# A change to a kernel

A Trainium2 kernel in raw Bass. Each change is traced through the code before it is run; then its result is given, and at the end why.

## The inputs

From the reference program:

~~~python
D_MODEL = 1024
BATCH = 1
SEQ = 256
DEPTH = 2
CHUNK = 64
N_MIXERS = 2
N_SSM_LAYERS = (DEPTH + N_MIXERS - 1) // N_MIXERS
N_ATTN_LAYERS = DEPTH // N_MIXERS
SSM_GROUP = 16
SSM_GROUPS = D_MODEL // SSM_GROUP
SSM_STATE = 64
DT_MIN = 1e-3
DT_MAX = 1e-1
DIFF_HEAD_DIM = 64
DIFF_HEADS = D_MODEL // (2 * DIFF_HEAD_DIM)
V_HEAD_DIM = 2 * DIFF_HEAD_DIM
ROPE_THETA = 10000.0
Q_BLOCK = 128
N_EXPERT_GROUPS = 4
EXPERTS_PER_GROUP = 8
TOP_K = 2
D_EXPERT = D_MODEL // 4
EPS = 1e-6
kernel_name = "hybrid_s5_diffattn_hiermoe_stream"
_drawn_inputs = setup_inputs
def setup_inputs(seed: int = 0) -> dict:
    key = jax.random.key(seed)
    ks = jax.random.split(key, 32)
    f32 = jnp.float32
    def nrm(k, shape, scale):
        return jax.random.normal(k, shape, f32) * scale
    NA, NB, L = N_SSM_LAYERS, N_ATTN_LAYERS, DEPTH
    G, P, HG = SSM_GROUPS, SSM_STATE, SSM_GROUP
    NG, NE, F = N_EXPERT_GROUPS, EXPERTS_PER_GROUP, D_EXPERT
    D = D_MODEL
    n_idx = jnp.arange(P, dtype=f32)
    return {
        'x': nrm(ks[0], (BATCH, SEQ, D), 1.0),
        'norm_mix_g': 1.0 + nrm(ks[1], (L, D), 0.02),
        'norm_ffn_g': 1.0 + nrm(ks[2], (L, D), 0.02),
        'final_norm_g': 1.0 + nrm(ks[3], (D,), 0.02),
        'ssm_w_in': nrm(ks[4], (NA, D, D), D ** -0.5),
        'ssm_lam_re': -0.5 + nrm(ks[5], (NA, G, P), 0.01),
        'ssm_lam_im': math.pi * n_idx + nrm(ks[6], (NA, G, P), 0.01),
        'ssm_log_dt': jax.random.uniform(ks[7], (NA, G), f32, math.log(DT_MIN), math.log(DT_MAX)),
        'ssm_b_re': nrm(ks[8], (NA, G, P, HG), (0.5 / HG) ** 0.5),
        'ssm_b_im': nrm(ks[9], (NA, G, P, HG), (0.5 / HG) ** 0.5),
        'ssm_c_re': nrm(ks[10], (NA, G, HG, P), (0.5 / P) ** 0.5),
        'ssm_c_im': nrm(ks[11], (NA, G, HG, P), (0.5 / P) ** 0.5),
        'ssm_d': nrm(ks[12], (NA, D), 1.0),
        'ssm_w_glu': nrm(ks[13], (NA, D, 2 * D), D ** -0.5),
        'attn_w_qkv': nrm(ks[14], (NB, D, 3 * D), D ** -0.5),
        'attn_lambda_q1': nrm(ks[15], (NB, DIFF_HEAD_DIM), 0.1),
        'attn_lambda_k1': nrm(ks[16], (NB, DIFF_HEAD_DIM), 0.1),
        'attn_lambda_q2': nrm(ks[17], (NB, DIFF_HEAD_DIM), 0.1),
        'attn_lambda_k2': nrm(ks[18], (NB, DIFF_HEAD_DIM), 0.1),
        'attn_subln_g': 1.0 + nrm(ks[19], (NB, V_HEAD_DIM), 0.02),
        'attn_w_o': nrm(ks[20], (NB, D, D), D ** -0.5),
        'moe_w_router_group': nrm(ks[21], (L, D, NG), D ** -0.5),
        'moe_b_router_group': nrm(ks[22], (L, NG), 0.01),
        'moe_w_router_expert': nrm(ks[23], (L, D, NG, NE), D ** -0.5),
        'moe_b_router_expert': nrm(ks[24], (L, NG, NE), 0.01),
        'moe_w_gate': nrm(ks[25], (L, NG, NE, D, F), D ** -0.5),
        'moe_w_up': nrm(ks[26], (L, NG, NE, D, F), D ** -0.5),
        'moe_w_down': nrm(ks[27], (L, NG, NE, F, D), F ** -0.5),
    }
def setup_inputs(seed=0):
    import zlib
    import numpy as np
    out = dict(_drawn_inputs(seed))
    spreads = {}
    factors = {'final_norm_g': 3.013, 'ssm_lam_re': 8.0, 'attn_subln_g': 3.108}
    for name, (base, spread) in spreads.items():
        noise = np.random.default_rng([zlib.crc32(name.encode()), seed]).standard_normal(out[name].shape)
        drawn = base * np.exp(spread * noise) if base else spread * noise
        out[name] = __import__('jax').numpy.asarray(drawn.astype(out[name].dtype))
    for name, factor in factors.items():
        out[name] = (out[name] * factor).astype(out[name].dtype)
    return out
~~~

## The kernel

This version passes the check below. Parts that the changes do not touch are left out, as marked.

~~~python
import math
from contextlib import ExitStack
import numpy as np
import concourse.bass as bass
from concourse import mybir
F32 = mybir.dt.float32
I32 = mybir.dt.int32
BF16 = mybir.dt.bfloat16
ALU = mybir.AluOpType
ACT = mybir.ActivationFunctionType
AX = mybir.AxisListType
P = 128
D = 1024
T = 256
TT = T // P
KD = D // P
EPS = 1e-6
SB = 4
M = T // SB
PAIRS = 32
PC = 32
OCT = 8
# ... lines 23 to 25 left out
NG, NE, FE = 4, 8, 256
E = NG * NE
# ... lines 28 to 31 left out
UNIT = 4096
UNITS = 6
NO = -1.0e30
C_ID = 0
# ... lines 36 to 44 left out
def constants():
# ... lines 46 to 54 left out
    cos, sin = np.cos(ang).astype(np.float32), np.sin(ang).astype(np.float32)
# ... lines 56 to 62 left out
def spread(ap, axis, n):
    a = ap.unsqueeze(axis)
    shape = list(a.shape)
    shape[axis] = n
    return a.to_broadcast(shape)
def build(nc, a, out):
    with ExitStack() as ctx:
# ... lines 70 to 72 left out
        def sem(name):
            return ctx.enter_context(nc.semaphore(name))
        ring = sb("ring", [P, UNITS, UNIT])
        x = sb("x", [P, TT, D])
        xr = sb("xr", [P, TT, KD, P])
        hT = sb("hT", [P, KD, T])
        gains = sb("gains", [P, 2, D])
        con = sb("con", [P, C_N])
        wr = sb("wr", [P, 2, KD, NG + E])
        rb = sb("rb", [P, 2, NG + E])
        small = sb("small", [P, 64])
        cum = [sb(f"cum{l}", [P, 17], I32) for l in range(2)]
        work = sb("work", [P, 18560])
        ps = ctx.enter_context(nc.psum_tensor("ps", [P, 8, 512], F32))
        ident = con[:, C_ID:C_ID + P]
        before = con[:, C_BEFORE:C_BEFORE + P]
        ones = con[:, C_ONES:C_ONES + P]
        def part(off, n):
# ... lines 91 to 116 stand in the diff
        W1T = pre[:, 2048:4096].rearrange("p (i r c) -> p i r c", i=2, r=OCT)
        Bn = pre[:, 4096:5120].rearrange("p (i r c) -> p i r c", i=2, r=PAIRS)
        Bb = pre[:, 5120:6144].rearrange("p (i r c) -> p i r c", i=2, r=PAIRS)
        Cn = pre[:, 6144:7168].rearrange("p (i c s) -> p i c s", i=2, c=KD)
        Cc = pre[:, 7168:8192].rearrange("p (i r c) -> p i r c", i=2, r=PAIRS)
# ... lines 122 to 131 stand in the diff
        o += 1024
        sel = part(o, 128).bitcast(BF16).rearrange("p (a s) -> p a s", a=TT)
        o += 128
        scw = part(o, 256).rearrange("p (a s) -> p a s", a=TT)
        o += 256
        sil = part(o, 256)
# ... lines 138 to 184 left out
        s_con, s_x, s_lam, s_bc, s_router, s_gain0, s_gain, s_att, s_wo = (
            sem(n) for n in ("con_in", "x_in", "lam_in", "bc_in", "router_in", "gain0_in", "gain_in", "att_in", "wo_in"))
        landed = [sem(f"landed{u}") for u in range(UNITS)]
        used = [sem(f"used{u}") for u in range(UNITS)]
        out_done = sem("out_done")
        dstep, pstep = sem("dve_steps"), sem("pool_steps")
        squares, var_ready, root_ready, normed = (sem(n) for n in ("squares", "var_ready", "root_ready", "normed"))
        hT_psum, hT_ready = sem("hT_psum"), sem("hT_ready")
        mixed = sem("mixed")
# ... lines 194 to 205 stand in the diff
        logits_done, gate_sub, gate_exp, mask_ready, pos_done, cum_ready = (
            sem(n) for n in ("logits_done", "gate_sub", "gate_exp", "mask_ready", "pos_done", "cum_ready"))
        sel_built, sel_ready, sw_turned, sw_ready, gathered, xg_ready = (
            sem(n) for n in ("sel_built", "sel_ready", "sw_turned", "sw_ready", "gathered", "xg_ready"))
        hidT_kept, down_ready, back_ready = sem("hidT_kept"), sem("down_ready"), sem("back_ready")
        gu_done, sil_ready, hid_ready, hid_turned, down_done, y_ready, scattered, x_added = (
            sem(n) for n in ("gu_done", "sil_ready", "hid_ready", "hid_turned", "down_done",
                             "y_ready", "scattered", "x_added"))
        qkv_done, qkv_kept, v_kept, qk_turned, qkT_ready = (
            sem(n) for n in ("qkv_done", "qkv_kept", "v_kept", "qk_turned", "qkT_ready"))
        lam_sum, lam_exp = sem("lam_sum"), sem("lam_exp")
        scores_done, peak_ready, exp_ready, att_ready, att_turned, attT_ready, av_done = (
            sem(n) for n in ("scores_done", "peak_ready", "exp_ready", "att_ready", "att_turned", "attT_ready", "av_done"))
        osq, ovar, oroot, o_ready, o_turned, oT_ready, wo_done = (
            sem(n) for n in ("osq", "ovar", "oroot", "o_ready", "o_turned", "oT_ready", "wo_done"))
        final_ready = sem("final_ready")
        win = [ring[:, u, :].rearrange("p (k n) -> p k n", k=KD) for u in range(UNITS)]
        gu = [ring[:, u, :].rearrange("p (e g k f) -> p e g k f", e=QE, g=2, k=2) for u in range(4)]
        dn = [ring[:, 4 + u, :].rearrange("p (e n) -> p e n", e=QE) for u in range(2)]
        def qround(l, q):
            return l * (NQ + 1) + 1 + q
        MOST = 2 * MAXPASS * NQ
        def passes_of(eng, l, q):
            return (eng.value_load(cum[l][0:1, bass.ds(q + NQ, 1)], min_val=0, max_val=MOST),
# ... lines 230 to 258 stand in the diff
                    w = a[name][l].rearrange("g e r c -> (g e) (r c)")
                    return w[bass.ds(q * QE, QE), :]
                base = l + 1 + before_q
                for u in range(4):
                    sp.wait_ge(used[u], base)
                    for g, name in enumerate(("moe_w_gate", "moe_w_up")):
                        src = experts(name).rearrange("e (p n) -> p e n", p=P)[:, :, 512 * u:512 * u + 512]
                        sp.dma_start(gu[u][:, :, g, :, :].rearrange("p e k f -> p e (k f)"), src).then_inc(landed[u], 16)
                for u in range(2):
                    sp.wait_ge(used[4 + u], base)
                    src = experts("moe_w_down").rearrange("e (k p n) -> p k e n", k=2, p=P)
                    for half in range(2):
                        sp.dma_start(dn[u][:, 2 * half:2 * half + 2, :],
                                     src[:, u, 2 * half:2 * half + 2, :]).then_inc(landed[4 + u], 16)
            for l in range(2):
                before_q = 0 if l == 0 else total
                quartet(l, 0)
                if l == 0:
                    sp.wait_ge(g_ready, 64)
                    sp.wait_ge(mixed, 4)
                    sp.dma_start(wo, a["attn_w_o"][0].rearrange("(k p) n -> p k n", p=P)).then_inc(s_wo, 16)
                sp.wait_ge(cum_ready, l + 1)
# ... lines 281 to 284 left out
                if l == 0:
                    for u in range(UNITS):
                        sp.wait_ge(used[u], total + 1)
                        columns(u, a["attn_w_qkv"][0], 512 * u, True)
            for tt in range(TT):
                sp.wait_ge(final_ready, tt + 1)
                sp.dma_start(out[0, tt * P:(tt + 1) * P, :], xr[:, tt, :, :].rearrange("p k q -> p (k q)")).then_inc(out_done, 16)
            sp.wait_ge(out_done, 32)
        @block.gpsimd
        def _(pool):
            def gain(i, src):
                pool.dma_start(gains[:, i % 2, :], src.partition_broadcast(P)).then_inc(s_gain, 16)
            def pool_link(ins, n):
# ... lines 298 to 312 stand in the diff
                pw = lambda i: spread(Pw[:, i, 1:5, pr].rearrange("p j r -> p r j"), 3, 16)
                cc = lambda i: spread(Cc[:, i, pr, :], 2, SB)
                for i in range(2):
                    pool.tensor_tensor(v4(t3), pw(0 if i == 0 else 2), cc(0), ALU.mult).then_inc(pstep, 1)
                    pool_link(pool.tensor_tensor(v4(t4), pw(1 if i == 0 else 0), cc(1), ALU.mult), n + 2)
                    for g in range(2):
                        h = slice(64 * g, 64 * g + 64)
                        dst = W2[h, i, pr, :].rearrange("p r (s c) -> p r s c", s=SB)[:, :, :, 16 * g:16 * g + 16]
                        ins = pool.tensor_tensor(dst, v4(t3)[h], v4(t4)[h], ALU.subtract)
                        if g == 0:
                            ins.then_inc(pstep, 1)
# ... lines 324 to 329 stand in the diff
                    pool.tensor_tensor(xr[:], xr[:], parts[i], ALU.subtract).then_inc(rest_ready, 1)
            split(0)
            for i, g in ((2, a["norm_mix_g"][1]), (3, a["norm_ffn_g"][1]), (4, a["final_norm_g"])):
                pool.wait_ge(s_gain, 16 * (i - 1))
                pool.wait_ge(normed, 2 * (i - 1))
                if i == 4:
# ... lines 336 to 338 left out
            pool.wait_ge(s_gain, 64)
        @block.scalar
        def _(act):
            def dma(dst, src, s):
                act.dma_start(dst, src).then_inc(s, 16)
            dma(lam[:, 0, :], a["ssm_lam_re"][0].rearrange("(r g) p -> r (g p)", g=2), s_lam)
# ... lines 345 to 358 stand in the diff
                                   accum_out=small[:, 8 + tt:9 + tt]).then_inc(squares, 1)
                act.wait_ge(var_ready, i + 1)
                act.activation(small[:, 12:14], small[:, 10:12], ACT.Sqrt).then_inc(root_ready, 1)
                if i < 4:
                    act.wait_ge(hT_psum, i + 1)
                    for b in range(4):
                        act.copy(hT[:, 2 * b:2 * b + 2, :].rearrange("p k t -> p (k t)"), ps[:, b, :]).then_inc(hT_ready, 1)
            act.wait_ge(s_x, 16)
            norm(0)
            act.wait_ge(s_lam, 64)
            act.activation(small[0:32, 2:4], small[0:32, 0:2], ACT.Exp).then_inc(dt_ready, 1)
            act.wait_ge(er_ready, 1)
            act.activation(lam[:, 4, :], lam[:, 2, :], ACT.Exp).then_inc(sin_ready, 1)
            act.wait_ge(arg_ready, 1)
            act.activation(lam[:, 5, :], lam[:, 5, :], ACT.Sin).then_inc(sin_ready, 1)
            act.activation(lam[:, 6, :], lam[:, 6, :], ACT.Sin).then_inc(sin_ready, 1)
# ... lines 375 to 410 stand in the diff
                    quad, s = n // 4, n % 4
                    src = ps[32 * s:32 * s + 32, b, :].rearrange("p (c a m) -> p c a m", c=2, a=4)[:, :, quad, :]
                    dst = gT[32 * quad:32 * quad + 32, 2 * b:2 * b + 2, :].rearrange("p c (m s) -> p c m s", s=SB)[:, :, :, s]
                    act.activation(dst, src, ACT.Gelu_apprx_tanh).then_inc(g_ready, 1)
            for n in range(4):
# ... lines 416 to 419 left out
            def moe(l):
                act.wait_ge(logits_turned, l + 1)
                act.copy(lgT[0:NG + E, :], ps[0:NG + E, 4, 0:T]).then_inc(logits_kept, 1)
                act.copy(parts[0], xr[:]).then_inc(part_ready, 1)
# ... lines 424 to 427 left out
                for i in range(2):
                    act.wait_ge(rest_ready, 2 * l + i + 1)
                    act.copy(parts[i + 1], xr[:]).then_inc(part_ready, 1)
                act.wait_ge(cum_ready, l + 1)
                with act.Fori(0, NQ) as q:
                    n0, passes = passes_of(act, l, q)
                    with act.Fori(0, passes) as p:
                        n = n0 + p
                        act.wait_ge(sw_turned, n + 1)
                        act.copy(kept[:, bass.ds(p, 1), 256:512].rearrange("p n c -> p (n c)"), ps[:, 3, 0:256]).then_inc(sw_ready, 1)
                        act.wait_ge(gathered, 2 * n + 2)
                        act.copy(xg[:, 4:8, :].rearrange("p k s -> p (k s)"), ps[:, 1, :]).then_inc(xg_ready, 1)
                        act.wait_ge(gu_done, n + 1)
                        act.activation(sil, ps[:, 2, 0:256], ACT.Silu).then_inc(sil_ready, 1)
                    with act.Fori(0, passes) as p:
# ... lines 443 to 445 left out
                        act.copy(swT, kept[:, bass.ds(p, 1), 256:512].rearrange("p n c -> p (n c)")).then_inc(back_ready, 1)
                        act.wait_ge(down_done, n + 2)
                        act.copy(yy[:, 0:512], ps[:, 4, :]).then_inc(y_ready, 1)
                total = passes_through(act, l)
                act.wait_ge(x_added, 2 * total + 2)
# ... lines 451 to 467 left out
            def soft(g):
                b, _, heads, sbank, _, _, _ = groups[g]
                keys = P * (b + 1)
                row = soft_row[:, g % 2, :]
# ... lines 472 to 529 left out
        def _(dve):
            count = [0]
            def link(ins):
                count[0] += 1
                ins.then_inc(dstep, 1)
                dve.wait_ge(dstep, count[0])
            TTo, TS, STT, RED = dve.tensor_tensor, dve.tensor_scalar, dve.scalar_tensor_tensor, dve.tensor_reduce
            def norm(i):
                dve.wait_ge(squares, 2 * i + 2)
                TS(small[:, 10:12], small[:, 8:10], 1.0 / D, EPS, ALU.mult, ALU.add).then_inc(var_ready, 1)
# ... lines 540 to 544 left out
                    dve.wait_ge(s_gain, 16 * i)
                for tt in range(TT):
                    if i < 4:
                        STT(xr[:, tt, :, :], x[:, tt, :].rearrange("p (q k) -> p k q", k=KD), small[:, 14 + tt:15 + tt],
                            gains[:, i % 2, :].rearrange("p (q k) -> p k q", k=KD), ALU.mult, ALU.mult).then_inc(normed, 1)
# ... lines 550 to 556 stand in the diff
            V = lambda n: lam2[:, n, :]
            dve.wait_ge(dt_ready, 1)
            dtb = spread(small[0:32, 2:4], 2, 64)
            two = lambda v: v.rearrange("p (g c) -> p g c", g=2)
            TTo(two(L(2)), two(L(0)), dtb, ALU.mult).then_inc(er_ready, 1)
            link(TTo(two(L(3)), two(L(1)), dtb, ALU.mult))
# ... lines 563 to 575 left out
            dve.sem_inc(arg_ready, 1)
# ... lines 577 to 583 left out
            link(TS(V(3), V(1), -1.0, None, ALU.add))
            link(TTo(V(4), V(3), L(0), ALU.mult))
            link(TTo(V(5), V(2), L(1), ALU.mult))
            link(TTo(V(4), V(4), V(5), ALU.add))
            link(TTo(V(5), V(2), L(0), ALU.mult))
            link(TTo(V(6), V(3), L(1), ALU.mult))
# ... lines 590 to 622 stand in the diff
            for i in range(2):
                TTo(r16(t1), Bn[:, i, :, :], spread(sc2[:, 0, :], 2, 16), ALU.mult)
                link(TTo(r16(t2), Bn[:, 1 - i, :, :], spread(sc2[:, 1, :], 2, 16), ALU.mult))
# ... lines 626 to 641 stand in the diff
                if o >= 1:
                    dve.wait_ge(w1_turned, o)
                for i in range(2):
                    TTo(v3(t1), pw(0), bb(i), ALU.mult)
                    link(TTo(v3(t2), pw(1), bb(1 - i), ALU.mult))
                    for g in range(2):
                        h = slice(64 * g, 64 * g + 64)
                        ins = TTo(W1[h, i, :, 1:4, 16 * g:16 * g + 16], v3(t1)[h], v3(t2)[h], ALU.add if i else ALU.subtract)
                        if g == 0:
                            ins.then_inc(dstep, 1)
# ... lines 652 to 671 stand in the diff
                link(TTo(sig[:, 1, :], ps[:, 4 + 2 * (n % 2), :], sig[:, 0, :], ALU.mult))
                TTo(x[:, tt, 512 * c:512 * c + 512], x[:, tt, 512 * c:512 * c + 512], sig[:, 1, :], ALU.add).then_inc(mixed, 1)
            def first_best(dst, v, n, best, tmp, least):
                link(RED(best, v, AX.X, ALU.max))
                link(TTo(tmp, v, spread(best, 2, n), ALU.is_equal))
                link(STT(tmp, tmp, -16.0, spread(con[:, C_SLOT:C_SLOT + n], 1, TT), ALU.mult, ALU.add))
                link(RED(least, tmp, AX.X, ALU.min))
                link(TTo(dst, tmp, spread(least, 2, n), ALU.is_equal))
            def moe(l):
# ... lines 681 to 683 left out
                dve.wait_ge(s_router, 128)
# ... lines 685 to 688 left out
                TTo(r(8, 4), gl, spread(c2(0), 2, NG), ALU.subtract).then_inc(gate_sub, 1)
# ... lines 690 to 706 left out
                TTo(r(128, 8), r(64, 8), spread(c2(0), 2, NE), ALU.subtract).then_inc(gate_sub, 1)
# ... lines 708 to 796 left out
            def rotate(tt, c):
# ... lines 798 to 805 left out
                src = ps[:, c if tt == 0 else c % 2, :].rearrange("p (h n) -> p h n", h=8)
# ... lines 807 to 812 left out
            def peak(g):
                b, _, heads, sbank, _, _, _ = groups[g]
                keys = P * (b + 1)
                row = soft_row[:, g % 2, :]
# ... lines 817 to 823 left out
            def combine(g):
                b, _, heads, _, _, _, _ = groups[g]
                keys = P * (b + 1)
                row = soft_row[:, g % 2, :]
# ... lines 828 to 840 left out
            def norm_o(b):
# ... lines 842 to 851 left out
                TTo(hv, hv, spread(subg, 1, H), ALU.mult).then_inc(o_ready, 1)
# ... lines 853 to 884 left out
        def _(pe):
            mm = pe.matmul
            def turn(i):
                pe.wait_ge(normed, 2 * i + 2)
                for k in range(KD):
                    for tt in range(TT):
                        ins = pe.transpose(ps[:, k // 2, 256 * (k % 2) + P * tt:256 * (k % 2) + P * tt + P], xr[:, tt, k, :], ident)
                ins.then_inc(hT_psum, 1)
            for first in (down_done, scattered):
# ... lines 894 to 903 stand in the diff
                for c in range(KD):
                    for g in range(2):
# ... lines 906 to 915 stand in the diff
                ins.then_inc(u_done, 1)
# ... lines 917 to 929 stand in the diff
                    for r in range(OCT):
# ... lines 931 to 966 stand in the diff
                    pe.wait_ge(mixed, n - 1)
                for half in range(2):
                    u = 2 + 2 * half + c
                    pe.wait_ge(landed[u], 32)
                    for k in range(KD):
# ... lines 972 to 979 left out
                if n == 3:
                    pe.wait_ge(glu_done, 4)
                    for u in (4, 5):
                        pe.sem_inc(used[u], 1)
            def moe(l):
                pe.wait_ge(hT_ready, 8 * (l + 1))
                pe.wait_ge(s_router, 128)
# ... lines 987 to 998 left out
                mm(ps[:, 5, 192:224], ones, msk[:, 1, :], start=False, stop=True).then_inc(pos_done, 1)
                pe.wait_ge(cum_ready, l + 1)
                pe.wait_ge(part_ready, 3 * l + 3)
                with pe.Fori(0, NQ) as q:
                    n0, passes = passes_of(pe, l, q)
                    rounds = (q + (qround(l, 0) + 1)) * 32
                    with pe.Fori(0, passes) as p:
                        n = n0 + p
                        pe.wait_ge(sel_ready, 2 * (n + q) + (2 * (NQ + 1) * l + 3))
# ... lines 1008 to 1202 left out
~~~

## The check

Each version is built for the chip and then run in the instruction-level simulator with its race detector on. The run must end, and the outputs must be finite and agree with the reference within bounds. A version can fail by a data race, a semaphore race, a deadlock, NaN or inf, wrong values, a read of memory that it has not written, or a refusal by the build. The simulator fills memory that was never written with NaN and refuses most reads of bytes that still belong to an earlier tile. The race detector takes semaphore waits and drains, with what follows from them, as order. Queue order serves between TensorE's matmuls and transposes, except in the row-tile case below; on another engine it does not order a compute instruction's write after an earlier compute instruction's read, whatever the distance. It also counts as data races, when nothing orders them, two engines on one PSUM bank and 32-partition quadrant, reads included; two matmuls from different row tiles of one tiling mode into one bank and quadrant; and two Pool instructions in which different Q7 cores both read or both write the same 16 partitions, the cores being counted from each operand's start partition. A wait on an engine's compute instruction covers its earlier compute instructions. Most reads of SBUF or PSUM bytes last written under another tensor's name are refused, padding included.

## Change 1, to the kernel above

~~~diff
--- before.py
+++ after.py
@@ -91,26 +91,26 @@
             return work[:, off:off + n]
         Fw = part(0, 4096).rearrange("p (r c) -> p r c", r=PAIRS)
         W2 = part(4096, 8192).rearrange("p (i r c) -> p i r c", i=2, r=PAIRS)
-        X = part(12288, (M + 1) * 64).rearrange("p (m i r) -> p m i r", i=2, r=PAIRS)
-        o = 12288 + (M + 1) * 64
+        X = part(12288, 64 * M).rearrange("p (o i r m) -> p o i r m", o=PAIRS // OCT, i=2, r=OCT)
+        o = 12288 + 64 * M
         Pw = part(o, 3 * 5 * PAIRS).rearrange("p (i j r) -> p i j r", i=3, j=5)
         o += 480
-        LB = part(o, 64).rearrange("p (i r) -> p i r", i=2)
-        o += 64
-        LA = part(o, 64).rearrange("p (i r) -> p i r", i=2)
-        o += 64
         sc2 = part(o, 64).rearrange("p (i r) -> p i r", i=2)
         o += 64
         dcol = part(o, 8)
         o += 8
+        turns = part(o, 576).rearrange("p (i n r) -> p i n r", i=2, n=9)
+        o += 576
+        turns8 = part(o, 512).rearrange("p (i n r) -> p i n r", i=2, n=8)
+        o += 512
+        turns2 = part(o, 128).rearrange("p (i n r) -> p i n r", i=2, n=2)
+        o += 128
         skip = part(o, 256).rearrange("p (q c) -> p q c", q=KD)
-        o += 256
-        step = part(o, 256).rearrange("p (n i r) -> p n i r", n=4, i=2)
         o += 256
         drep = part(o, 128)
         o += 128
         assert o <= 18560
-        U4 = hT[:].rearrange("p k t -> p (k t)").rearrange("p (r m) -> p r m", r=PAIRS)
+        U4 = gains[:].rearrange("p a n -> p (a n)").rearrange("p (r m) -> p r m", r=PAIRS)
         gT = xr[:].rearrange("p a k q -> p (a k q)").rearrange("p (c t) -> p c t", c=KD)
         pre = ring[:, 3:6, :].rearrange("p u n -> p (u n)")
         W1 = pre[:, 0:2048].rearrange("p (i r j c) -> p i r j c", i=2, r=OCT, j=SB)
@@ -122,10 +122,14 @@
         Cb = pre[:, 8192:10240].rearrange("p (i r c) -> p i r c", i=2, r=PAIRS)
         t1 = pre[:, 10240:10752]
         t2 = pre[:, 10752:11264]
+        table = ring[:, 2, :].rearrange("p (i r m) -> p i r m", i=2, r=PAIRS)
         lam = pre[0:32, 11264:12288].rearrange("p (n c) -> p n c", c=P)
         lam2 = work[0:32, 12352:13376].rearrange("p (n c) -> p n c", c=P)
         t3 = xr[:, 0, 0:4, :].rearrange("p k q -> p (k q)")
         t4 = xr[:, 0, 4:8, :].rearrange("p k q -> p (k q)")
+        decay = ([pre[:, 6144 + 512 * n:6656 + 512 * n] for n in range(2)] +
+                 [xr[:, 1, 4 * n:4 * n + 4, :].rearrange("p k q -> p (k q)") for n in range(2)])
+        rot1, rot2 = pre[:, 4096:5120], pre[:, 11264:12288]
         sig = part(12288, 1024).rearrange("p (n c) -> p n c", n=2)
         o = 0
         xg = part(o, 1024).rearrange("p (k s) -> p k s", k=KD)
@@ -194,12 +198,12 @@
         dt_ready, er_ready, arg_ready, sin_ready = (sem(n) for n in ("dt_ready", "er_ready", "arg_ready", "sin_ready"))
         lam_ready, lam_psum, c_psum, c_ready = (sem(n) for n in ("lam_ready", "lam_psum", "c_psum", "c_ready"))
         cleared = sem("cleared")
-        u_done, u4_act, u4_dve = sem("u_done"), sem("u4_act"), sem("u4_dve")
+        u_done, u4_ready = sem("u_done"), sem("u4_ready")
         w1_ready, w2_ready, w1_turned, w1T_ready = (sem(n) for n in ("w1_ready", "w2_ready", "w1_turned", "w1T_ready"))
         part_ready, rest_ready = sem("part_ready"), sem("rest_ready")
         k_done, k_ready, f_ready, v_done, v_ready = (sem(n) for n in ("k_done", "k_ready", "f_ready", "v_done", "v_ready"))
         bbar_ready, pow_ready, w1_first = sem("bbar_ready"), sem("pow_ready"), sem("w1_first")
-        drep_ready, prod_a, prod_b, summed, state = (sem(n) for n in ("drep_ready", "prod_a", "prod_b", "summed", "state"))
+        turns_ready, table_ready, decay_ready, state = (sem(n) for n in ("turns_ready", "table_ready", "decay_ready", "state"))
         y_done, g_ready = sem("y_done"), sem("g_ready")
         glu_done, sig_ready, glu_prod = sem("glu_done"), sem("sig_ready"), sem("glu_prod")
         logits_turned, logits_kept = sem("logits_turned"), sem("logits_kept")
@@ -230,29 +234,44 @@
                     eng.value_load(cum[l][0:1, bass.ds(q, 1)], min_val=1, max_val=MAXPASS))
         def passes_through(eng, l):
             return eng.value_load(cum[l][0:1, 2 * NQ:2 * NQ + 1], min_val=0, max_val=MOST)
-        def stack(copy, n):
+        def stack(copy, half, n):
             quad, j = n // 4, n % 4
-            ups = ps[:, 0:4, :].rearrange("p b n -> p (b n)").rearrange("p (c m s) -> p c m s", c=KD, s=SB)
-            dst = U4[32 * j:32 * j + 32, :, :].rearrange("p (c a) m -> p c a m", a=4)[:, :, quad, :]
+            ups = ps[:, 2 * half:2 * half + 2, :].rearrange("p b n -> p (b n)").rearrange("p (c m s) -> p c m s", c=KD // 2, s=SB)
+            dst = U4[32 * j:32 * j + 32, :, :].rearrange("p (c a) m -> p c a m", a=4)[:, 4 * half:4 * half + 4, quad, :]
             return copy(dst, ups[32 * quad:32 * quad + 32, :, :, SB - 1 - j])
+        def table_of(o):
+            pr = slice(OCT * o, OCT * o + OCT)
+            high = lambda i: spread(turns8[:, i, :, pr].rearrange("p n r -> p r n"), 3, 8)
+            low = lambda i: spread(turns[:, i, 0:8, pr].rearrange("p n r -> p r n"), 2, 8)
+            place = lambda i: table[:, i, pr, :].rearrange("p r (h l) -> p r h l", h=8)
+            return high, low, place
         block = ctx.enter_context(nc.Block())
         @block.sync
         def _(sp):
+            sp.dma_start(x[:], a["x"].rearrange("b (a p) d -> p (b a) d", p=P)).then_inc(s_x, 16)
             sp.dma_start(con[:], a["con"]).then_inc(s_con, 16)
-            sp.dma_start(x[:], a["x"].rearrange("b (a p) d -> p (b a) d", p=P)).then_inc(s_x, 16)
             def columns(u, w, c0, kp):
                 src = w.rearrange("(p k) n -> p k n" if kp else "(k p) n -> p k n", k=KD)
                 for half in range(2):
                     sp.dma_start(win[u][:, 4 * half:4 * half + 4, :],
                                  src[:, 4 * half:4 * half + 4, c0:c0 + 512]).then_inc(landed[u], 16)
             sp.dma_start(gains[:, 0, :], a["norm_mix_g"][0].partition_broadcast(P)).then_inc(s_gain0, 16)
-            for u in range(2):
-                columns(u, a["ssm_w_in"][0], 512 * u, True)
-            columns(2, a["ssm_w_glu"][0], 0, False)
+            columns(0, a["ssm_w_in"][0], 0, True)
+            for i, n in enumerate(("re", "im")):
+                sp.dma_start(Bn[:, i, :, :], a["ssm_b_" + n][0].rearrange("(r g) p h -> (g p) r h", g=2)).then_inc(s_bc, 16)
+                sp.dma_start(Cn[:, i, :, :], a["ssm_c_" + n][0].rearrange("(c g) h p -> (g h) c p", g=8)).then_inc(s_bc, 16)
+            columns(1, a["ssm_w_in"][0], 512, True)
+            for l in range(2):
+                sp.dma_start(wr[:, l, :, 0:NG], a["moe_w_router_group"][l].rearrange("(p k) n -> p k n", k=KD)).then_inc(s_router, 16)
+                sp.dma_start(wr[:, l, :, NG:], a["moe_w_router_expert"][l].rearrange("(p k) g e -> p k (g e)", k=KD)).then_inc(s_router, 16)
+                sp.dma_start(rb[:, l, 0:NG], a["moe_b_router_group"][l].partition_broadcast(P)).then_inc(s_router, 16)
+                sp.dma_start(rb[:, l, NG:], a["moe_b_router_expert"][l].rearrange("g e -> (g e)").partition_broadcast(P)).then_inc(s_router, 16)
             sp.wait_ge(v_done, 8)
             sp.wait_ge(w1T_ready, 16)
             sp.wait_ge(k_done, 4)
-            for u in range(3, 6):
+            columns(3, a["ssm_w_glu"][0], 512, False)
+            sp.wait_ge(state, 4)
+            for u in (2, 4, 5):
                 columns(u, a["ssm_w_glu"][0], 512 * (u - 2), False)
             def quartet(l, q):
                 def experts(name):
@@ -298,15 +317,16 @@
                 ins.then_inc(pstep, 1)
                 pool.wait_ge(pstep, n)
             pool.memset(part(0, 12288), 0.0).then_inc(cleared, 1)
-            pool.memset(X[:, 0, :, :], 0.0).then_inc(cleared, 1)
             pool.memset(pre[:, 8192:10240], 0.0).then_inc(cleared, 1)
             pool.memset(pre[:, 0:2048], 0.0).then_inc(cleared, 1)
-            gain(1, a["norm_ffn_g"][0])
-            pool.wait_ge(cleared, 4)
+            pool.wait_ge(cleared, 3)
             pool.wait_ge(hT_psum, 1)
             pool.wait_ge(pow_ready, 1)
             pool.wait_ge(c_ready, 2)
+            for v in decay:
+                pool.memset(v.rearrange("p (r m) -> p r m", r=OCT)[:, :, 0:1], 0.0).then_inc(cleared, 1)
             v4 = lambda v: v.rearrange("p (r j c) -> p r j c", r=OCT, j=SB)
+            v8 = lambda v: v.rearrange("p (r h l) -> p r h l", r=OCT, h=8)
             n = 0
             for o in range(PAIRS // OCT):
                 pr = slice(OCT * o, OCT * o + OCT)
@@ -324,6 +344,17 @@
                     pool_link(ins, n + 4)
                     n += 4
                 pool.sem_inc(w2_ready, 1)
+                if o >= 2:
+                    pool.wait_ge(turns_ready, 1)
+                    high, low, place = table_of(o)
+                    for i, op in enumerate((ALU.subtract, ALU.add)):
+                        pool.tensor_tensor(v8(t3), high(0), low(i), ALU.mult).then_inc(pstep, 1)
+                        pool_link(pool.tensor_tensor(v8(t4), high(1), low(1 - i), ALU.mult), n + 2)
+                        pool_link(pool.tensor_tensor(place(i), v8(t3), v8(t4), op), n + 3)
+                        n += 3
+                    pool.sem_inc(table_ready, 1)
+            pool.wait_ge(y_done, PAIRS)
+            gain(1, a["norm_ffn_g"][0])
             def split(l):
                 for i in range(2):
                     pool.wait_ge(part_ready, 3 * l + i + 1)
@@ -345,14 +376,6 @@
             dma(lam[:, 1, :], a["ssm_lam_im"][0].rearrange("(r g) p -> r (g p)", g=2), s_lam)
             dma(small[0:32, 0:2], a["ssm_log_dt"][0].rearrange("(r g) -> r g", g=2), s_lam)
             dma(drep[0:8, :], a["ssm_d"][0].rearrange("(c p) -> c p", p=P), s_lam)
-            for i, n in enumerate(("re", "im")):
-                dma(Bn[:, i, :, :], a["ssm_b_" + n][0].rearrange("(r g) p h -> (g p) r h", g=2), s_bc)
-                dma(Cn[:, i, :, :], a["ssm_c_" + n][0].rearrange("(c g) h p -> (g h) c p", g=8), s_bc)
-            for l in range(2):
-                dma(wr[:, l, :, 0:NG], a["moe_w_router_group"][l].rearrange("(p k) n -> p k n", k=KD), s_router)
-                dma(wr[:, l, :, NG:], a["moe_w_router_expert"][l].rearrange("(p k) g e -> p k (g e)", k=KD), s_router)
-                dma(rb[:, l, 0:NG], a["moe_b_router_group"][l].partition_broadcast(P), s_router)
-                dma(rb[:, l, NG:], a["moe_b_router_expert"][l].rearrange("g e -> (g e)").partition_broadcast(P), s_router)
             def norm(i):
                 for tt in range(TT):
                     act.activation(xr[:, tt, :, :].rearrange("p k q -> p (k q)"), x[:, tt, :], ACT.Square,
@@ -375,36 +398,42 @@
             act.wait_ge(c_psum, 1)
             for i in range(2):
                 act.copy(Cc[:, i, :, :].rearrange("p r c -> p (r c)"), ps[:, 4 + i, :]).then_inc(c_ready, 1)
-            act.wait_ge(u_done, 8)
-            for n in range(8):
-                stack(act.copy, n).then_inc(u4_act, 1)
-            act.wait_ge(bbar_ready, 1)
-            act.wait_ge(cleared, 4)
+            act.wait_ge(lam_psum, 8)
             for o in range(PAIRS // OCT):
-                if o >= 1:
-                    act.wait_ge(w1_turned, o)
-                    act.wait_ge(k_done, o)
+                act.copy(decay[o].rearrange("p (r m) -> p r m", r=OCT)[:, :, 1:M],
+                         spread(ps[:, 7, OCT * o:OCT * o + OCT], 2, M - 1)).then_inc(decay_ready, 1)
+            def first(o):
                 for i in range(2):
                     for g in range(2):
                         h = slice(64 * g, 64 * g + 64)
                         act.copy(W1[h, i, :, 0, 16 * g:16 * g + 16], Bb[h, i, OCT * o:OCT * o + OCT, :]).then_inc(w1_first, 1)
+            act.wait_ge(u_done, 4)
+            act.wait_ge(normed, 2)
+            for n in range(16):
+                stack(act.copy, 0, n).then_inc(u4_ready, 1)
+            act.wait_ge(bbar_ready, 1)
+            act.wait_ge(cleared, 3)
+            first(0)
+            act.wait_ge(u_done, 8)
+            for n in range(16):
+                stack(act.copy, 1, n).then_inc(u4_ready, 1)
+            for o in range(PAIRS // OCT):
                 act.wait_ge(w1_turned, o + 1)
                 if o >= 1:
                     act.wait_ge(v_done, 2 * o)
                 for b in range(4):
                     act.copy(W1T[:, b // 2, 4 * (b % 2):4 * (b % 2) + 4, :].rearrange("p r c -> p (r c)"),
                              ps[:, b, :]).then_inc(w1T_ready, 1)
-                act.wait_ge(v_done, 2 * o + 2)
-                for b in range(2):
-                    src = ps[:, 4 + b, :].rearrange("p (r i m) -> p m i r", r=4, i=2)
-                    for i in range(2):
-                        act.copy(X[:, 1:M + 1, i, OCT * o + 4 * b:OCT * o + 4 * b + 4], src[:, :, i, :]).then_inc(v_ready, 1)
+                if o + 1 < PAIRS // OCT:
+                    act.wait_ge(k_done, o + 1)
+                    first(o + 1)
             act.wait_ge(k_ready, 1)
             for j in range(SB):
                 for r in range(4):
                     kps = ps[32 * r:32 * r + 32, 6:8, :].rearrange("p b n -> p (b n)").rearrange("p (q n) -> p q n", q=KD)
                     dst = Fw[32 * j:32 * j + 32, :, :].rearrange("p (q a) n -> p q a n", a=4)[:, :, r, 32 * (3 - j):P]
                     act.copy(dst, kps[:, :, 0:32 * (j + 1)]).then_inc(f_ready, 1)
+            act.wait_ge(table_ready, 4)
             for b in range(4):
                 act.wait_ge(y_done, 8 * b + 8)
                 for n in range(16):
@@ -550,7 +579,7 @@
                     else:
                         STT(xr[:, tt, :, :].rearrange("p k q -> p (k q)"), x[:, tt, :], small[:, 14 + tt:15 + tt],
                             gains[:, i % 2, :], ALU.mult, ALU.mult).then_inc(final_ready, 1)
-            for first in (state, x_added, x_added, y_ready, sel_ready, hidT_kept):
+            for first in (x_added, x_added, y_ready, sel_ready, hidT_kept):
                 dve.sem_inc(first, 1)
             norm(0)
             L = lambda n: lam[:, n, :]
@@ -590,33 +619,47 @@
             link(TTo(V(5), V(5), V(6), ALU.subtract))
             link(TTo(V(3), V(4), V(0), ALU.mult))
             link(TTo(V(4), V(5), V(0), ALU.mult))
+            link(TTo(V(7), L(4), L(4), ALU.mult))
+            link(TTo(V(7), V(7), V(7), ALU.mult))
             dve.sem_inc(lam_ready, 1)
-            dve.wait_ge(lam_psum, 5)
-            TP = ps[:, 6, 0:128].rearrange("p (n r) -> p n r", n=4)
+            dve.wait_ge(lam_psum, 8)
+            TP = ps[:, 6, 0:192].rearrange("p (n r) -> p n r", n=6)
             dve.memset(Pw[:, 0, 0, :], 1.0)
             dve.memset(Pw[:, 1:3, 0, :], 0.0)
+            dve.memset(turns[:, 0, 0, :], 1.0)
+            dve.memset(turns[:, 1, 0, :], 0.0)
+            dve.memset(turns8[:, 0, 0, :], 1.0)
+            dve.memset(turns8[:, 1, 0, :], 0.0)
+            dve.memset(X[:].rearrange("p o i r m -> p (o i r) m")[:, :, 0:1], 0.0)
             dve.tensor_copy(Pw[:, 0, 1, :], TP[:, 0, :])
             dve.tensor_copy(Pw[:, 1, 1, :], TP[:, 1, :])
+            dve.tensor_copy(turns2[:, :, 0, :], TP[:, 4:6, :])
             dve.tensor_copy(sc2[:], TP[:, 2:4, :])
-            link(dve.tensor_copy(dcol, ps[:, 6, 128:136]))
+            link(dve.tensor_copy(dcol, ps[:, 6, 192:200]))
             TTo(skip, spread(con[:, C_SKIP:C_SKIP + PC], 1, KD), spread(dcol, 2, PC), ALU.mult)
-            sq = step[:, :, :, :].rearrange("p n i r -> p (n i) r")
-            def cmul(lo, n, by, base):
-                r = lambda i: Pw[:, i, base:base + n, :]
-                b = lambda i: spread(Pw[:, i, by, :], 1, n)
-                TTo(sq[:, 0:n, :], r(0), b(0), ALU.mult)
-                link(TTo(sq[:, 2:2 + n, :], r(1), b(1), ALU.mult))
-                link(TTo(Pw[:, 0, lo:lo + n, :], sq[:, 0:n, :], sq[:, 2:2 + n, :], ALU.subtract))
-                TTo(sq[:, 0:n, :], r(0), b(1), ALU.mult)
-                link(TTo(sq[:, 2:2 + n, :], r(1), b(0), ALU.mult))
-                link(TTo(Pw[:, 1, lo:lo + n, :], sq[:, 0:n, :], sq[:, 2:2 + n, :], ALU.add))
-            cmul(2, 1, 1, 1)
-            cmul(3, 2, 2, 1)
+            def cmul(dst, n, v, w):
+                s = [t1[:, 128 * k:128 * k + 32 * n].rearrange("p (n r) -> p n r", n=n) for k in range(4)]
+                TTo(s[0], v(0), w(0), ALU.mult)
+                TTo(s[1], v(1), w(1), ALU.mult)
+                TTo(s[2], v(0), w(1), ALU.mult)
+                link(TTo(s[3], v(1), w(0), ALU.mult))
+                TTo(dst(0), s[0], s[1], ALU.subtract)
+                link(TTo(dst(1), s[2], s[3], ALU.add))
+            def powers(table, lo, n, by, base):
+                cmul(lambda i: table[:, i, lo:lo + n, :], n,
+                     lambda i: table[:, i, base:base + n, :], lambda i: spread(table[:, i, by, :], 1, n))
+            def to_one(table, n):
+                s = [t[:, 0:32 * n].rearrange("p (n r) -> p n r", n=n) for t in (t1, t2)]
+                v = [table[:, i, 1:n + 1, :] for i in range(2)]
+                TTo(s[0], v[0], v[0], ALU.mult)
+                link(TTo(s[1], v[1], v[1], ALU.mult))
+                link(TTo(s[0], s[0], s[1], ALU.add))
+                link(TS(s[0], s[0], -0.5, 1.5, ALU.mult, ALU.add))
+                TTo(v[0], v[0], s[0], ALU.mult)
+                link(TTo(v[1], v[1], s[0], ALU.mult))
+            powers(Pw, 2, 1, 1, 1)
+            powers(Pw, 3, 2, 2, 1)
             link(TS(Pw[:, 2, 1:5, :], Pw[:, 1, 1:5, :], -1.0, None, ALU.mult))
-            dve.tensor_copy(LA[:, 0, :], Pw[:, 0, 4, :])
-            dve.tensor_copy(LA[:, 1, :], Pw[:, 0, 4, :])
-            dve.tensor_copy(LB[:, 0, :], Pw[:, 2, 4, :])
-            link(dve.tensor_copy(LB[:, 1, :], Pw[:, 1, 4, :]))
             dve.sem_inc(pow_ready, 1)
             dve.wait_ge(s_bc, 64)
             r16 = lambda v: v.rearrange("p (r c) -> p r c", r=PAIRS)
@@ -626,16 +669,13 @@
                 link(TTo(Bb[:, i, :, :], r16(t1), r16(t2), ALU.add if i else ALU.subtract))
             dve.sem_inc(bbar_ready, 1)
             dve.wait_ge(c_ready, 2)
-            dve.wait_ge(cleared, 4)
+            dve.wait_ge(cleared, 3)
             for g in range(2):
                 h = slice(64 * g, 64 * g + 64)
                 dve.tensor_copy(Cb[h, 0, :, 16 * g:16 * g + 16], Cc[h, 0, :, :])
                 link(TS(Cb[h, 1, :, 16 * g:16 * g + 16], Cc[h, 1, :, :], -1.0, None, ALU.mult))
-            dve.wait_ge(u_done, 8)
-            for n in range(8, 16):
-                stack(dve.tensor_copy, n).then_inc(u4_dve, 1)
             v3 = lambda v: v[:, 0:OCT * 48].rearrange("p (r j c) -> p r j c", r=OCT, j=3)
-            for o in range(PAIRS // OCT):
+            def weights(o):
                 pr = slice(OCT * o, OCT * o + OCT)
                 pw = lambda i: spread(Pw[:, i, 1:4, pr].rearrange("p j r -> p r j"), 3, 16)
                 bb = lambda i: spread(Bb[:, i, pr, :], 2, 3)
@@ -652,20 +692,67 @@
                             count[0] += 1
                     link(ins)
                 dve.sem_inc(w1_ready, 1)
+            weights(0)
+            cmul(lambda i: turns2[:, i, 1:2, :], 1, lambda i: turns2[:, i, 0:1, :], lambda i: turns2[:, i, 0:1, :])
+            cmul(lambda i: turns[:, i, 1:2, :], 1, lambda i: turns2[:, i, 1:2, :], lambda i: turns2[:, i, 1:2, :])
+            to_one(turns, 1)
+            powers(turns, 2, 1, 1, 1)
+            powers(turns, 3, 2, 2, 1)
+            powers(turns, 5, 4, 4, 1)
+            to_one(turns, 8)
+            dve.tensor_copy(turns8[:, 0, 1, :], turns[:, 0, 8, :])
+            link(dve.tensor_copy(turns8[:, 1, 1, :], turns[:, 1, 8, :]))
+            powers(turns8, 2, 1, 1, 1)
+            powers(turns8, 3, 2, 2, 1)
+            powers(turns8, 5, 3, 4, 1)
+            to_one(turns8, 7)
+            dve.sem_inc(turns_ready, 1)
+            v8 = lambda v: v.rearrange("p (r h l) -> p r h l", r=OCT, h=8)
+            for o in range(2):
+                high, low, place = table_of(o)
+                for i, op in enumerate((ALU.subtract, ALU.add)):
+                    TTo(v8(t1), high(0), low(i), ALU.mult)
+                    link(TTo(v8(t2), high(1), low(1 - i), ALU.mult))
+                    link(TTo(place(i), v8(t1), v8(t2), op))
+                dve.sem_inc(table_ready, 1)
+            def states(o):
+                pr = slice(OCT * o, OCT * o + OCT)
+                dve.wait_ge(v_done, 2 * o + 2)
+                dve.wait_ge(table_ready, 4 if o >= 2 else 2)
+                v = ps[:, 4:6, :].rearrange("p b n -> p (b n)").rearrange("p (r i m) -> p i r m", r=OCT, i=2)[:, :, :, 0:M - 1]
+                z = X[:, o, :, :, 1:M]
+                cos = spread(table[:, 0, pr, 1:M], 1, 2)
+                sin = table[:, 1, pr, 1:M]
+                r1, r2 = (b.rearrange("p (i r m) -> p i r m", i=2, r=OCT)[:, :, :, 1:M] for b in (rot1, rot2))
+                TTo(z, v, cos, ALU.mult)
+                TTo(r1[:, 0], v[:, 1], sin, ALU.mult)
+                link(TTo(r1[:, 1], v[:, 0], sin, ALU.mult))
+                dve.sem_inc(v_ready, 1)
+                TTo(z[:, 0], z[:, 0], r1[:, 0], ALU.add)
+                link(TTo(z[:, 1], z[:, 1], r1[:, 1], ALU.subtract))
+                if o == 0:
+                    dve.wait_ge(decay_ready, 4)
+                    dve.wait_ge(cleared, 7)
+                for i in range(2):
+                    lane = X[:, o, i, :, :].rearrange("p r m -> p (r m)")
+                    ins = dve.tensor_tensor_scan(lane, decay[o], lane, 0.0, ALU.mult, ALU.add)
+                    if i == 0:
+                        ins.then_inc(dstep, 1)
+                        count[0] += 1
+                link(ins)
+                TTo(r2, z, cos, ALU.mult)
+                TTo(r1[:, 0], z[:, 1], sin, ALU.mult)
+                link(TTo(r1[:, 1], z[:, 0], sin, ALU.mult))
+                TTo(z[:, 0], r2[:, 0], r1[:, 0], ALU.subtract)
+                link(TTo(z[:, 1], r2[:, 1], r1[:, 1], ALU.add))
+                dve.sem_inc(state, 1)
+            for o in range(3):
+                weights(o + 1)
+                states(o)
             dve.wait_ge(k_done, 4)
             taps = ps[:, 6:8, :].rearrange("p b n -> p (b n)").rearrange("p (q n) -> p q n", q=KD)[:, :, 0:PC]
             TTo(taps, taps, skip, ALU.add).then_inc(k_ready, 1)
-            dve.wait_ge(v_ready, 16)
-            for m in range(M):
-                dve.wait_ge(state, m + 1)
-                TTo(step[:, 0, :, :], LA[:], X[:, m, :, :], ALU.mult).then_inc(prod_a, 1)
-                TTo(step[:, 1, 0, :], LB[:, 0, :], X[:, m, 1, :], ALU.mult).then_inc(prod_b, 1)
-                TTo(step[:, 1, 1, :], LB[:, 1, :], X[:, m, 0, :], ALU.mult).then_inc(prod_b, 1)
-                dve.wait_ge(prod_a, m + 1)
-                TTo(step[:, 2, :, :], step[:, 0, :, :], X[:, m + 1, :, :], ALU.add).then_inc(summed, 1)
-                dve.wait_ge(prod_b, 2 * m + 2)
-                dve.wait_ge(summed, m + 1)
-                TTo(X[:, m + 1, :, :], step[:, 2, :, :], step[:, 1, :, :], ALU.add).then_inc(state, 1)
+            states(3)
             for n in range(4):
                 tt, c = n // 2, n % 2
                 dve.wait_ge(sig_ready, n + 1)
@@ -894,10 +981,6 @@
                 pe.sem_inc(first, 1)
             pe.wait_ge(s_con, 16)
             turn(0)
-            pe.wait_ge(lam_ready, 1)
-            for n, v in enumerate((1, 2, 3, 4)):
-                pe.transpose(ps[:, 6, 32 * n:32 * n + 32], lam2[:, v, :], ident[0:32, 0:32]).then_inc(lam_psum, 1)
-            pe.transpose(ps[:, 6, 128:136], drep[0:8, :], ident[0:8, 0:8]).then_inc(lam_psum, 1)
             pe.wait_ge(s_bc, 64)
             idg = ident.rearrange("p (r g h) -> p r g h", g=2, h=16)
             for i in range(2):
@@ -906,10 +989,17 @@
                         ins = mm(ps[64 * g:64 * g + 64, 4 + i, 64 * c:64 * c + 64], Cn[:, i, c, :], idg[:, :, g, :],
                                  start=True, stop=True)
             ins.then_inc(c_psum, 1)
-            pe.wait_ge(hT_ready, 4)
             for c in range(KD):
                 if c % 4 == 0:
                     pe.wait_ge(landed[c // 4], 32)
+                if c == 0:
+                    pe.wait_ge(hT_ready, 4)
+                if c == 3:
+                    pe.wait_ge(lam_ready, 1)
+                    for n, row in enumerate([lam2[:, v, :] for v in (1, 2, 3, 4)] + [lam[:, v, :] for v in (5, 6)]):
+                        pe.transpose(ps[:, 6, 32 * n:32 * n + 32], row, ident[0:32, 0:32]).then_inc(lam_psum, 1)
+                    pe.transpose(ps[:, 7, 0:32], lam2[:, 7, :], ident[0:32, 0:32]).then_inc(lam_psum, 1)
+                    pe.transpose(ps[:, 6, 192:200], drep[0:8, :], ident[0:8, 0:8]).then_inc(lam_psum, 1)
                 for k in range(KD):
                     ins = mm(ps[:, c // 2, 256 * (c % 2):256 * (c % 2) + 256], win[c // 4][:, k, P * (c % 4):P * (c % 4) + P],
                              hT[:, k, :], start=(k == 0), stop=(k == KD - 1))
@@ -917,13 +1007,23 @@
             pe.wait_ge(u_done, 8)
             for u in range(2):
                 pe.sem_inc(used[u], 1)
+            def taps(o):
+                pe.wait_ge(w2_ready, o + 1)
+                for r in range(OCT):
+                    pair = OCT * o + r
+                    q = slice(32 * (pair % 4), 32 * (pair % 4) + 32)
+                    at0 = P * (pair // 4 % 4)
+                    for lo, hi, tap in ((0, PC, Cb), (PC, P, W2)):
+                        for i in range(2):
+                            ins = mm(ps[q, 6 + pair // 16, at0 + lo:at0 + hi], W1[:, i, r, 0, :], tap[:, i, pair, 0:hi - lo],
+                                     start=(i == 0), stop=(i == 1))
+                ins.then_inc(k_done, 1)
             for o in range(PAIRS // OCT):
                 pe.wait_ge(w1_ready, o + 1)
                 pe.wait_ge(w1_first, 4 * o + 4)
                 if o == 0:
-                    pe.wait_ge(u4_act, 8)
-                    pe.wait_ge(u4_dve, 8)
-                    pe.wait_ge(c_ready, 2)
+                    taps(0)
+                    pe.wait_ge(u4_ready, 32)
                 else:
                     pe.wait_ge(w1T_ready, 4 * o)
                 for i in range(2):
@@ -931,36 +1031,29 @@
                         ins = pe.transpose(ps[:, 2 * i + r // 4, P * (r % 4):P * (r % 4) + P],
                                            W1[:, i, r, :, :].rearrange("p j c -> p (j c)"), ident)
                 ins.then_inc(w1_turned, 1)
+                if o >= 1:
+                    taps(o)
+                if o >= 1:
+                    pe.wait_ge(v_ready, o)
+                pe.wait_ge(w1T_ready, 4 * o + 4)
                 for r in range(OCT):
-                    if r % 4 == 0 and o >= 1:
-                        pe.wait_ge(v_ready, 4 * o)
-                    if r == 0:
-                        pe.wait_ge(w1T_ready, 4 * o + 4)
                     for i in range(2):
                         ins = mm(ps[:, 4 + r // 4, P * (r % 4) + 64 * i:P * (r % 4) + 64 * i + 64], W1T[:, i, r, :],
                                  U4[:, OCT * o + r, :], start=True, stop=True)
                     if r % 4 == 3:
                         ins.then_inc(v_done, 1)
-                pe.wait_ge(w2_ready, o + 1)
-                for r in range(OCT):
-                    pair = OCT * o + r
-                    q = slice(32 * (pair % 4), 32 * (pair % 4) + 32)
-                    at0 = P * (pair // 4 % 4)
-                    for lo, hi, taps in ((0, PC, Cb), (PC, P, W2)):
-                        for i in range(2):
-                            ins = mm(ps[q, 6 + pair // 16, at0 + lo:at0 + hi], W1[:, i, r, 0, :], taps[:, i, pair, 0:hi - lo],
-                                     start=(i == 0), stop=(i == 1))
-                ins.then_inc(k_done, 1)
             def y(pair):
                 return ps[:, pair // 8, 64 * (pair % 8):64 * (pair % 8) + 64]
             pe.wait_ge(f_ready, 16)
-            for r in range(PAIRS):
-                mm(y(r), Fw[:, r, :], U4[:, r, :], start=(r % 8 == 0), stop=False, skip_group_check=True)
-            pe.wait_ge(state, M + 1)
-            for r in range(PAIRS):
-                for i in range(2):
-                    ins = mm(y(r), W2[:, i, r, :], X[:, 0:M, i, r], start=False, stop=(i == 1), skip_group_check=True)
-                ins.then_inc(y_done, 1)
+            for o in range(4):
+                for r in range(OCT * o, OCT * o + OCT):
+                    mm(y(r), Fw[:, r, :], U4[:, r, :], start=(r % 8 == 0), stop=False, skip_group_check=True)
+                pe.wait_ge(state, o + 1)
+                for r in range(OCT):
+                    for i in range(2):
+                        ins = mm(y(OCT * o + r), W2[:, i, OCT * o + r, :], X[:, o, i, r, :], start=False, stop=(i == 1),
+                                 skip_group_check=True)
+                    ins.then_inc(y_done, 1)
             for n in range(4):
                 tt, c = n // 2, n % 2
                 if n >= 2:
~~~

### Trace

1. Hunks in order.
- `work`: `X` becomes [o,i,r,m] at 12288..16384; `turns`, `turns8`, `turns2` added; `U4` moves from `hT` to `gains`.
- `table` = ring unit 2; `decay` = `pre` 6144..7168 (`Cn`) and `xr[:,1]`; `rot1` over `Bn`, `rot2` over `lam`.
- Semaphores `u4_ready`, `turns_ready`, `table_ready`, `decay_ready` added.
- `stack` takes a half; `table_of` added.
- SP: B, C and router DMAs move here; GLU loads wait `state` 4.
- Pool: fewer memsets, `decay` column 0, table octets 2 and 3, `gain(1)` after `y_done` 32.
- ACT: `decay` fill from bank 7, `first`, 32 stack copies.
- DVE: `turns` powers, table octets 0 and 1, `states` with scans.
- - PE: 8 transposes at c == 3 into banks 6 and 7, `taps` moved, y matmuls per octet.

2. Space. From 16384: 480+64+8+576+512+128+256+128 = 2152, so o = 18536 ≤ 18560. `U4` needs 32×64 = 2048 = 2×1024 floats of `gains`. `table` needs 2×32×64 = 4096 = UNIT. All three fit.

3. Counts.
- `lam_psum`: 6+1+1 = 8, as waited.
- `cleared`: 3, then 4 more, 7. Can different increments meet 3? The `decay` memsets follow `pool.wait_ge(cleared, 3)`, so no.
- `u4_ready`: 16+16 = 32.
- `table_ready`: DVE gives 2, Pool gives 2. ACT waits 4, the full total. `states(0)` and `states(1)` wait 2, after DVE's own two `sem_inc` on the same queue. Pool's increments are unordered with that wait, but the count already stands at 2 or more there. This is a weak spot and a possible semaphore race.
- `state`: the preset is removed; four increments against PE's `o + 1` and SP's 4.

4. Banks 6 and 7 at start. PE transposes write bank 6 (columns 0..200) and bank 7 (0..32), each incrementing `lam_psum`. DVE reads bank 6 after `dve.wait_ge(lam_psum, 8)`; ACT reads `ps[:, 7, OCT * o:OCT * o + OCT]` after `act.wait_ge(lam_psum, 8)`. The banks differ, so the two readers do not collide. Next writer is `taps(0)`: pairs 0..7 give `6 + pair // 16` = bank 6. It follows `w1_ready` 1, which follows DVE's `link(dve.tensor_copy(dcol, ...))`. Bank 7 is first written at `taps(2)` (pair 16), after `w1_first` 12, an ACT instruction later than the decay copies. Both banks are ordered.

5. `decay` over `Cn` and `xr[:,1]`. PE reads `Cn` until `c_psum` 1. ACT waits `c_psum` 1 before the `Cc` copies; Pool waits `c_ready` 2. PE reads `xr` until `hT_psum` 1, which ACT waits inside `norm(0)` and Pool waits directly. Pool writes column 0, ACT columns 1..63: disjoint bytes. The scan waits `decay_ready` 4 and `cleared` 7. Who overwrites `xr` next? The Gelu writes to `gT` wait `y_done` 8b+8 and `table_ready` 4. For b = 0, `dst` is `gT[:, 0:2, :]` = `xr` floats 0..512, which is `t3`; `table_ready` 4 covers Pool's use. `decay[2]` is floats 1024..1536 (b = 2, `y_done` 24, after `state` 3); `decay[3]` is 1536..2048 (b = 3, after `state` 4). Each write trails its scan.

6. `U4` over `gains`. DVE's `norm(0)` reads `gains[:,0]`; `act.wait_ge(normed, 2)` precedes the stack copies. `gain(1)` waits `y_done` 32, after the last `U4` read by in-order matmuls. Gain 2 follows `s_gain` 16. That aliasing holds.

7. Banks 0..3 during the u matmuls. Half 0 reads banks 0 and 1 after `u_done` 4 (c = 0..3), while c = 4..7 write banks 2 and 3. Half 1 waits `u_done` 8. W1 transposes into banks 0..3 wait `u4_ready` 32. No overlap arises.

8. `Cb` before `taps(0)`. DVE writes `Cb` ending in `link`, before `weights(0)` and `w1_ready` 1, which PE waits. `W1` rewrite: `weights(o)` waits `dve.wait_ge(w1_turned, o)` and writes j = 1..3; `taps` reads only j = 0, rewritten by `first(o + 1)` after `k_done` o+1. Disjoint or ordered.

9. `rot1` over `Bn` and `rot2` over `lam`. `Bn` was last read by linked DVE ops. `lam` rows 5 and 6 are read by PE before `lam_psum` 8. Inside `states`, each reuse of `r1` follows a `link`, and `TTo(r2, z, cos, ...)` follows `link(ins)`. `dve.sem_inc(v_ready, 1)` follows the link on the last read of banks 4 and 5; PE waits `v_ready` o. Ring units 4 and 5 reload after `state` 4; unit 3 (`W1`, `W1T`) after `v_done` 8 and `k_done` 4.

10. The y phase, banks 0..3. `y(pair)` = `ps[:, pair // 8, 64 * (pair % 8):...]`, so octet o owns bank o. PE order: octet 0 Fw matmuls, wait `state` 1, W2 matmuls, `y_done` 1..8; then octet 1 into bank 1. ACT for b = 0 waits `y_done` 8 and reads `ps[32 * s:32 * s + 32, b, :]`, bank 0, while PE writes bank 1. Is bank 0 free before the Fw matmuls? `pe.wait_ge(f_ready, 16)` covers ACT's earlier W1T copies of banks 0..3. `start=(r % 8 == 0)` clears the bank once; later pairs use disjoint columns, overwrite, then accumulate. That is the first idiom in the Trainium skill, "PSUM — Partial Sum Buffer".

11. Banks 6 and 7 at the end. DVE: `dve.wait_ge(k_done, 4)`, `TTo(taps, taps, skip, ALU.add).then_inc(k_ready, 1)`; ACT waits `k_ready` 1. In sequence.

12. Progress. DVE: `weights(1)` needs `w1_turned` 1, which needs `taps(0)`, `w2_ready` 1 (Pool: `pow_ready`, `c_ready`) and `u4_ready` 32. `states(0)` needs `v_done` 2, needing `w1T_ready` 4. PE o = 1 needs `w1_ready` 2 and `v_ready` 1, both reached. Last trip: `weights(3)`, `states(2)` needs `v_done` 6 and `table_ready` 4; Pool needs only `turns_ready`. `lam_ready` comes from the `lam` chain; PE waits it at c = 3 after `hT_ready` 4, and ACT's sines follow `norm(0)`. No cycle appears.

13. Neighbours on DVE. `cmul` writes `s[0..3]` in `t1` (n ≤ 4 gives 128 floats each), each trip ending in a link. `weights` ends in `link(ins)`. The `X` memset precedes `link(... dcol ...)`; `lam2` (12352..13376) lies inside `X`, but PE's reads end at `lam_psum` 8. Unlinked `TTo(skip, ...)` is covered by later links. In the scan both inputs start at partition 0.

14. Values. `table[m]` = e^{iθm} with θ four times the unit angle, m = 8h+l. `z[m]` takes `v[m-1]` times e^{-iθm} (re: v0·cos + v1·sin; im: v1·cos − v0·sin). The scan gives s[m] = |λ|⁴·s[m-1] + z[m], reset by decay 0 at m = 0; `V(7)` = `L(4)`⁴. Rotating back gives X[m] = λ⁴·X[m-1] + v[m-1], the old recurrence. This needs `lam` row 5 to be the cosine and row 6 the sine, and `L(4)`, rows 5 and 6 left intact; those lines (563 to 583) are left out.

15. Remaining suspicion from step 3. `dve.wait_ge(table_ready, 2)` in `states(0)`: Pool's two increments need only `turns_ready` 1 and have no order with this wait. Step 3 called the count already met, but the wait can be met by DVE+DVE, or with Pool's increments mixed in; Pool may raise the semaphore to 3 or 4 before or after it, and Pool's first increment may even arrive before DVE's second. Different increments can therefore meet the wait, and neither is ordered with it. The data stays safe through DVE's own links, yet the semaphore pattern is the one the check names.

16. Weighing. No data race, deadlock or unwritten read was found. The one fault is the shared `table_ready`, incremented from DVE and Pool, with a partial wait of 2 in `states(0)` and `states(1)`. Wrong values from the unseen row order rank below it. The forecast is a semaphore race on `table_ready`, with a fair chance that DVE's own preceding increments make the wait count as settled.

Verdict before the run: it fails with a semaphore race (chance of passing: 48 in 100).

### Result

The version passed the check.

## Why change 1 passed

A near version failed with a data race:

~~~text
PsumBankConflict: PSUM bank conflict (core 0): Activation READ(ps) and the earlier DVE READ(ps) both use PSUM bank 6, partitions 0-31, and nothing orders them: the earlier instruction is DVE instruction #43 and engine Activation is only synchronized with DVE instructions through #31.
Prior Instruction I-1120 : DVE TensorCopy out=[dt.float32@work_set+16928:[[18560, 128], [1, 8]]] in=[dt.float32@ps_set+3296:[[4096, 128], [1, 8]]]  update:S[dve_steps]++1
Current Instruction I-474 : ACT TensorCopy wait:S[lam_psum]>=8 out=[dt.float32@ring_set+18433:[[24576, 128], [64, 8], [1, 63]]] in=[dt.float32@ps_set+3200:[[4096, 128], [1, 8], [0, 63]]]  update:S[decay_ready]++1
~~~

From that version to this one (the hunks that bear on the fault; one other is left out):

~~~diff
--- before.py
+++ after.py
@@ -402,5 +402,5 @@
             for o in range(PAIRS // OCT):
                 act.copy(decay[o].rearrange("p (r m) -> p r m", r=OCT)[:, :, 1:M],
-                         spread(ps[:, 6, 128 + OCT * o:128 + OCT * o + OCT], 2, M - 1)).then_inc(decay_ready, 1)
+                         spread(ps[:, 7, OCT * o:OCT * o + OCT], 2, M - 1)).then_inc(decay_ready, 1)
             def first(o):
                 for i in range(2):
@@ -634,7 +634,7 @@
             dve.tensor_copy(Pw[:, 0, 1, :], TP[:, 0, :])
             dve.tensor_copy(Pw[:, 1, 1, :], TP[:, 1, :])
-            dve.tensor_copy(turns2[:, :, 0, :], TP[:, 5:7, :])
+            dve.tensor_copy(turns2[:, :, 0, :], TP[:, 4:6, :])
             dve.tensor_copy(sc2[:], TP[:, 2:4, :])
-            link(dve.tensor_copy(dcol, ps[:, 6, 224:232]))
+            link(dve.tensor_copy(dcol, ps[:, 6, 192:200]))
             TTo(skip, spread(con[:, C_SKIP:C_SKIP + PC], 1, KD), spread(dcol, 2, PC), ALU.mult)
             def cmul(dst, n, v, w):
@@ -997,7 +997,8 @@
                 if c == 3:
                     pe.wait_ge(lam_ready, 1)
-                    for n, row in enumerate([lam2[:, v, :] for v in (1, 2, 3, 4, 7)] + [lam[:, v, :] for v in (5, 6)]):
+                    for n, row in enumerate([lam2[:, v, :] for v in (1, 2, 3, 4)] + [lam[:, v, :] for v in (5, 6)]):
                         pe.transpose(ps[:, 6, 32 * n:32 * n + 32], row, ident[0:32, 0:32]).then_inc(lam_psum, 1)
-                    pe.transpose(ps[:, 6, 224:232], drep[0:8, :], ident[0:8, 0:8]).then_inc(lam_psum, 1)
+                    pe.transpose(ps[:, 7, 0:32], lam2[:, 7, :], ident[0:32, 0:32]).then_inc(lam_psum, 1)
+                    pe.transpose(ps[:, 6, 192:200], drep[0:8, :], ident[0:8, 0:8]).then_inc(lam_psum, 1)
                 for k in range(KD):
                     ins = mm(ps[:, c // 2, 256 * (c % 2):256 * (c % 2) + 256], win[c // 4][:, k, P * (c % 4):P * (c % 4) + P],
~~~

The weakest place is just after `lam_psum` reaches 8. ACT and DVE are released by the same count, and nothing orders one against the other. The rule is in the check, in the message, and in the Trainium skill, "PSUM — Partial Sum Buffer", and all three agree: two engines on one bank and 32-partition quadrant collide, even read against read; the message and the skill page show it on disjoint columns too.

The near version broke exactly there. I-474 reads `ps_set+3200` = 6×512+128, the decay copy from `ps[:, 6, 128 + OCT * o:128 + OCT * o + OCT]`. I-1120 reads `ps_set+3296` = 6×512+224, the `dcol` copy from `ps[:, 6, 224:232]`. The columns differ, but the bank is 6 for both, and ACT's `act.wait_ge(lam_psum, 8)` orders it after PE but, by the message, after DVE only through #31, while the `dcol` copy is #43.

This version separates the two readers by bank. `pe.transpose(ps[:, 7, 0:32], lam2[:, 7, :], ident[0:32, 0:32])` puts the decay row in bank 7, and ACT reads `ps[:, 7, OCT * o:OCT * o + OCT]`. DVE keeps bank 6 alone for `TP` and `dcol`.

The next write to bank 7 is `taps(2)`, since `6 + pair // 16` = 7 from pair 16. It follows `pe.wait_ge(w1_first, 4 * o + 4)` = 12, an ACT increment later than the decay copies, and the check lets a wait on an engine's compute instruction cover its earlier compute instructions. Behaviour on the chip: not run.

The trace in hindsight. Step 15 went wrong: "Different increments can therefore meet the wait, and neither is ordered with it." It assumed, without checking, that a second incrementing engine makes any partial wait ambiguous.

The printed code shows both `dve.sem_inc(table_ready, 1)` on DVE's own queue, each after a `link`, ahead of `dve.wait_ge(table_ready, 4 if o >= 2 else 2)`. The count is therefore at least 2 on every schedule, and Pool's increments can never release that wait early. The waits that need Pool's octets ask for 4, the full total. This is likely why nothing was reported, as no message names the semaphore. The pattern stands in the passing version.

Step 3 had the fact ("the count already stands at 2 or more there"), and step 16 ranked the doubt above it. Step 3's own "possible semaphore race" was the same false alarm. Step 1's "GLU loads wait `state` 4" is false for unit 3: `columns(3, ...)` is issued before `sp.wait_ge(state, 4)`, as step 9 has it. Step 4 closed the real risk correctly. Step 9 omits unit 2 (`table`), which `sp.wait_ge(state, 4)` also covers.

To carry over. When a change makes ACT and DVE read PSUM after the same PE semaphore, compare their banks and quadrants, not their columns. For a partial wait on a semaphore that two engines increment, check whether the waiting engine's own earlier increments already reach the value before forecasting a race.
